# A change to a kernel

A Trainium2 kernel in raw Bass. Each change is traced through the code before it is run; then its result is given, and at the end why.

## The inputs

From the reference program:

~~~python
D_MODEL = 1024
BATCH = 1
SEQ = 512
DEPTH = 1
DEC_BATCH = 1
DEC_SEQ = 256
PAST_LEN = 128
SSM_EXPAND = 2
D_INNER = SSM_EXPAND * D_MODEL
SSM_HEAD_DIM = 64
SSM_HEADS = D_INNER // SSM_HEAD_DIM
SSM_GROUPS = 8
HEADS_PER_GROUP = SSM_HEADS // SSM_GROUPS
D_STATE = 128
CONV_K = 5
CHUNK = 128
CONV_CH = D_INNER + 2 * SSM_GROUPS * D_STATE
DT_MIN = 1e-3
DT_MAX = 1e-1
POOL_WIDTH = D_MODEL
POOL_WINDOWS = (2, 4, 8, 16)
POOL_GROUPS = len(POOL_WINDOWS)
POOL_GROUP_DIM = POOL_WIDTH // POOL_GROUPS
N_EXPERTS = 16
CAPACITY_FACTOR = 2
EXPERT_FF = 2816
EPS = 1e-6
IN_COLS = D_INNER + CONV_CH + 2 * SSM_HEADS + POOL_WIDTH + 2 * D_MODEL
kernel_name = "hybrid_ssd_pool_ec_encoder"
~~~

The reference program's inputs, by name, type and shape:

~~~text
x_prompt: float32 [1, 512, 1024]
x_sample: float32 [1, 256, 1024]
norm_mix_w: float32 [1, 1024]
w_in: float32 [1, 1024, 9280]
conv_w: float32 [1, 5, 4096]
conv_b: float32 [1, 4096]
dt_bias_f: float32 [1, 32]
dt_bias_b: float32 [1, 32]
a_log_f: float32 [1, 32]
a_log_b: float32 [1, 32]
d_skip: float32 [1, 32]
ssm_norm_w: float32 [1, 2048]
w_ssm_out: float32 [1, 2048, 1024]
w_pool: float32 [1, 4, 256, 256]
pool_scale: float32 [1, 1024]
w_o: float32 [1, 1024, 1024]
norm_ffn_w: float32 [1, 1024]
w_router: float32 [1, 1024, 16]
w_gate: float32 [1, 16, 1024, 2816]
w_up: float32 [1, 16, 1024, 2816]
w_down: float32 [1, 16, 2816, 1024]
norm_final_w: float32 [1024]
~~~

## The kernel

This version passes the check below. Parts that the changes do not touch are left out, as marked.

~~~python
from contextlib import ExitStack
import concourse.bass as bass
from concourse import mybir
F32 = mybir.dt.float32
F32R = mybir.dt.float32r
I32 = mybir.dt.int32
U32 = mybir.dt.uint32
ALU = mybir.AluOpType
ACT = mybir.ActivationFunctionType
AX_X = mybir.AxisListType.X
P = 128
D = 1024
KD = D // P
SEQS = (512, 256)
T = sum(SEQS)
NT = T // P
NTP = SEQS[0] // P
G = 8
H = 4
# ... lines 20 to 31 left out
LAST = (14, 15, 16, 17, 18, 19, "p3", 20, 21, "p2", 22, "p1", 23, "p0")
# ... lines 33 to 35 left out
E = 16
CAPS = tuple(2 * s // E for s in SEQS)
SLOTS = sum(CAPS)
ROWS = 32 + E
FT = 2816 // P
BLOCKS = (4, 4, 4, 4, 3, 3)
# ... lines 42 to 50 stand in the diff
EPS = 1e-6
ACUM, DT, DTDE, DS, DC = range(5)
LOG_TERMS = 9
DEC = 3
# ... lines 55 to 58 left out
def chunk_col(c):
    return c * P + (4 if c >= NTP else 0)
# ... lines 61 to 66 left out
class Steps:
    def __init__(self, eng, sem, base=0):
        self.eng, self.sem, self.base, self.n = eng, sem, base, 0
    def __call__(self, ins):
        ins.then_inc(self.sem, 1)
        self.n += 1
        self.eng.wait_ge(self.sem, self.base + self.n)
class Alloc:
    def __init__(self, nc, ctx, held=None, cleared=()):
        self.nc, self.ctx, self.held, self.cleared = nc, ctx, held or ctx, list(cleared)
    def sb(self, name, shape, dt=F32):
        return self.ctx.enter_context(self.nc.sbuf_tensor(name, shape, dt))
    def ps(self, name, shape):
        return self.ctx.enter_context(self.nc.psum_tensor(name, shape, F32))
    def sem(self, name):
        return self.cleared.pop() if self.cleared else self.held.enter_context(self.nc.semaphore(name))
    def sems(self, *names):
        return [self.sem(n) for n in names]
def load_part(sp, A, raw, s_raw, c):
    b, part = divmod(c, 3)
    e, i = divmod(b, NB)
    w = BLOCKS[i] * D
# ... lines 89 to 95 stand in the diff
        h_hi, h_lo, edge, pscale, nw, fo, raw, wx_hi, wx_lo = held
        with ExitStack() as scan:
            b = Alloc(nc, scan)
            room = b.sb("room", [P, 4 * 2 * POOL_IN])
# ... lines 100 to 103 left out
            with ExitStack() as first:
                e = Alloc(nc, first)
                x_rows = e.sb("x_rows", [P, NT, D])
# ... lines 107 to 135 left out
        with ExitStack() as proj:
            up_a = Alloc(nc, proj)
            gt = up_a.sb("g_tab", [P, 2, 3, T])
            y_hi, y_lo = [None] * G, [None] * G
            y_hi[G - 1], y_lo[G - 1], y_hi[G - 2] = (up_a.sb(n, [P, 2, T], F32R) for n in ("y_hi7", "y_lo7", "y_hi6"))
            pool_room = up_a.sb("pool_room", [P, 1216])
# ... lines 142 to 151 stand in the diff
        wo_hi_t, wo_lo_t = (a.sb(n, [P, KD - 2, D], F32R) for n in ("wo_hi", "wo_lo"))
        nffn = a.sb("nffn", [P, D])
        a.sb("rest", [P, (4864 - 4 * D - 4 * KD * E - 32 * 5) // 4])
        wo_raw57 = a.sb("wo_raw57", [P, 3, D])
        pblk = a.sb("pblk", [P, NT - NTP, ROWS])
        pt, left = (a.sb(n, [ROWS, SEQS[0]]) for n in ("pt", "left"))
        tops = a.sb("tops", [ROWS, CAPS[0]])
        place = a.sb("place", [ROWS, CAPS[0]], U32)
        picks = a.sb("picks", [ROWS, CAPS[0]])
        sel = a.sb("sel", [P, NT - NTP, P])
# ... lines 162 to 168 stand in the diff
        out_buf = (fo[:], yt[:].rearrange("p i n -> p (i n)"))
        pad = room[:, 0:2 * CONV_IN].rearrange("p (s n) -> p s n", s=2)
        th = room[:, 2 * CONV_IN:2 * CONV_IN + 2 * CONV_OUT].rearrange("p (s n) -> p s n", s=2)
# ... lines 172 to 180 left out
        off_banks = a.ps("off_banks", [P, 1024])
# ... lines 182 to 195 left out
        p_o = pp
        p_t = off_banks
        p_l = ptr_bank
        p_s = pdg_bank
        p_list = off_banks[0:CAPS[0], 512:512 + E]
        p_first = off_banks[:, 0:CAPS[1]]
        m_par, s_ysp, s_wh, s_wl = a.sems("m_par", "s_ysp", "s_wh", "s_wl")
        s_raw = a.sems("s_raw0", "s_raw1")
# ... lines 204 to 221 left out
        s_x, s_xa, s_h2 = (a.sems(f"{n}0", f"{n}1") for n in ("r_x", "r_xa", "r_h2"))
        m_c, m_n, m_pr, m_pr2, s_woh, s_wol, s_wrn, s_init = a.sems(
            "r_c", "r_n", "r_pr", "r_pr2", "r_woh", "r_wol", "r_wrn", "r_init")
        s_o, s_x2, s_sq2, s_rs2, s_h, s_t, s_ht, s_l, s_mx, s_nb, s_e, s_den, s_pr = a.sems(
            "r_o", "r_x2", "r_sq", "r_rs", "r_h", "r_t", "r_ht", "r_l", "r_mx", "r_nb", "r_e", "r_den", "r_prob")
        s_pb, s_pt, s_cp, s_ch, s_picks, s_ia, s_idx, s_sel = a.sems(
# ... lines 228 to 236 left out
        prepared = (*m_x, *m_xT, m_small, m_const, m_ident, m_nmix, s_wdn, s_rb, s_ssq, s_rstd, s_rows, s_hT, s_dt, s_dve, s_act, s_cum, s_cumT, s_copy,
# ... lines 238 to 257 left out
        def last_outputs(x):
            at = LAST.index(x)
# ... lines 260 to 264 left out
        def ssm_weight(n):
            return 8 * G - 2 + len(LAST) + n
# ... lines 267 to 305 left out
        def _(sp):
            def load_xT(k):
                sp.dma_start(hT[:, k], A["xT"][k]).then_inc(m_xT[k], 16)
# ... lines 309 to 311 left out
            for m in range(2):
                sp.dma_start(raw[:, m], A["w_x"][0, m]).then_inc(s_raw[m], 16)
            load_xT(1)
            load_xT(2)
            sp.dma_start(ident[:], A["ident"]).then_inc(m_ident, 16)
# ... lines 317 to 321 left out
            def load(n, src):
                if n >= 2:
                    sp.wait_ge(s_wl, n - 1)
                sp.dma_start(raw[:, n % 2, 0:width(n)], src).then_inc(s_raw[n % 2], 16)
# ... lines 326 to 360 left out
            for k in range(2, 5):
                sp.dma_start(wo_raw[k], A["w_o"][k]).then_inc(s_wo[k], 16)
# ... lines 363 to 365 left out
            for k in range(5, KD):
                sp.dma_start(wo_raw[k], A["w_o"][k]).then_inc(s_wo[k], 16)
            sp.wait_ge(s_ml, KD)
            for t in range(2):
# ... lines 370 to 375 stand in the diff
                    sp.dma_start(probs_of(0, NTP), prob[:, 0:NTP]).then_inc(m_pr, 16)
                sp.wait_ge(s_x2, t + 1)
                sp.dma_start(xa[t * P:(t + 1) * P, :], x2[:, t % 2, :]).then_inc(s_xa[t % 2], 16)
                if t + 2 < NT:
# ... lines 380 to 392 stand in the diff
                if not (is0(gs) and c < DEC):
                    pool.wait_ge(s_y, 6 * gs + (c - DEC + 1))
                elif c == 0:
                    pool.wait_ge(m_acs, 32)
                pool.dma_start(dec[:, c % DEC].rearrange("p d h l -> p (d h) l"),
                               acs[gs * 2 * H:(gs + 1) * 2 * H, c * P:(c + 1) * P].partition_broadcast(P))\
# ... lines 399 to 437 left out
            def load_y(g):
                pool.dma_start(y_lo[g][:].bitcast(F32), ys[g]).then_inc(s_yld[g], 16)
            def load_gates(i):
                if i >= 2:
                    pool.wait_ge(s_ml, i - 1)
                pool.dma_start(gt[:, i % 2], gx[i].rearrange("k p t -> p k t")).then_inc(s_gt[i % 2], 16)
            def load_up(n):
# ... lines 445 to 447 left out
                for lo, hi, at in ((0, SEQS[0], POOL_AT[0]), (SEQS[0], T, POOL_AT[1])):
                    pool.dma_start(up[n % 2][:, :, at:at + hi - lo],
                                   us[2 * q:2 * q + 2, :, lo:hi].rearrange("i p t -> p i t")).then_inc(m_up[n % 2], 16)
# ... lines 451 to 456 left out
            pool.tensor_tensor(wdt[:], wdt[:], nmix[:].unsqueeze(2).to_broadcast([P, KD, NH]), ALU.mult).then_inc(s_wdn, 1)
# ... lines 458 to 503 left out
            pool.tensor_tensor(wr[:], wr[:], nffn_c[:].unsqueeze(2).to_broadcast([P, KD, E]), ALU.mult).then_inc(s_wrn, 1)
            pool.wait_ge(s_proj, summed(2 * KD - 1))
            pool.sem_inc(s_go, 1)
            for sem in prepared:
                pool.sem_clear(sem)
            pool.memset(pblk[:], -1.0).then_inc(s_init, 1)
            pool.memset(sel[:], 0.0).then_inc(s_init, 1)
            for t in range(NT):
                pool.wait_ge(s_sq2, t + 1)
# ... lines 513 to 516 left out
        def _(act):
            def high(n):
                act.wait_ge(s_raw[n % 2], 16 * (n // 2 + 1))
                if before(n):
                    act.wait_ge(s_proj, before(n))
                act.activation(unit(n, 0), raw[:, n % 2, 0:width(n)], ACT.Copy).then_inc(s_wh, 1)
            def fill_out(k):
# ... lines 524 to 526 left out
                if k < 8:
                    act.activation(out_buf[out_slot(n)], pp[k % 2][:, 0:T], ACT.Copy).then_inc(s_fe, 1)
# ... lines 529 to 551 left out
            def pooled_high(n):
                act.wait_ge(s_pool, n + 1)
                act.wait_ge(s_proj, mapped_in(POOL_ORDER[n - 1], 1) if n else projected(G - 1, 5))
                act.activation(pl_hi, pooled[1 - POOL_ORDER[n] % 2], ACT.Copy).then_inc(s_ph, 1)
# ... lines 556 to 583 left out
            def rows(gs, c):
# ... lines 585 to 590 left out
                act.activation(btok[:, c, :], ptr[:, 2, :], ACT.Copy).then_inc(s_xb, 1)
# ... lines 592 to 601 left out
            def square(gs, c):
# ... lines 603 to 607 left out
                act.activation(sqj[:], y[:, c, :], ACT.Square, accum_out=ssq[:, c:c + 1]).then_inc(s_sq, 1)
            def y_out(gy, c):
# ... lines 610 to 614 left out
                if c % YT == YT - 1:
                    act.wait_ge(s_yte, 6 * gy + c + 1)
                    act.dma_start(ys[gy][:, :, (c + 1 - YT) * P:(c + 1) * P], yt[:]).then_inc(s_ysp, 16)
# ... lines 618 to 631 left out
            def merged_high(i):
                act.wait_ge(s_mg, i + 1)
                act.activation(h_hi[:, i, :], gt[:, i % 2, 0, :], ACT.Copy).then_inc(s_mh, 1)
# ... lines 635 to 695 left out
            def last(gs, gy):
# ... lines 697 to 797 left out
                high(ssm_weight(2 * KD))
                high(ssm_weight(2 * KD + 1))
# ... lines 800 to 804 left out
            def wo_high(k):
                act.wait_ge(s_wo[k], 16)
                act.activation(wo_hi[k], wo_raw[k], ACT.Copy).then_inc(s_woh, 1)
            def row_square(t):
# ... lines 809 to 815 stand in the diff
                    act.wait_ge(s_l, t - 1)
                act.activation(hhT[:, t % 2].rearrange("p k n -> p (k n)"), p_t[:], ACT.Copy).then_inc(s_ht, 1)
            def softmax_exp(t):
                act.wait_ge(s_nb, 1 if t < NTP else 2)
                act.activation(prob[:, t, :], p_l[:, t * E:(t + 1) * E], ACT.Exp, bias=mxl[:, t:t + 1],
                               scale=rstd_r[:, t:t + 1], accum_out=den[:, t:t + 1]).then_inc(s_e, 1)
            def sums_out(lo, hi):
                for d, sign in enumerate((1.0, -1.0)):
                    rows_d = slice(d * G * H, (d + 1) * G * H)
                    ins = act.activation(acT[rows_d, lo:hi].rearrange("r c l -> r (c l)"), p_T[rows_d, 0:(hi - lo) * P],
                                         ACT.Copy, scale=sign)
                ins.then_inc(s_copy, 1)
            act.dma_start(nmix[:], A["norm_mix"]).then_inc(m_nmix, 16)
            def first_high(k):
                act.wait_ge(m_xT[k], 16)
                act.activation(h_hi[:, k, :], hT[:, k, :], ACT.Copy, scale=nmix[:, k:k + 1]).then_inc(s_hh, 1)
            def input_square(c):
                act.wait_ge(m_x[c], 16)
                act.activation(x_rows[:, c, :], x_rows[:, c, :], ACT.Square, accum_out=ssq_x[:, c:c + 1]).then_inc(s_ssq, 1)
# ... lines 835 to 845 left out
            for i, (lo, hi) in enumerate(parts):
                act.wait_ge(s_rows, i + 1)
                act.activation(rb[:, lo:hi], p_bc[:, lo:hi], ACT.Copy).then_inc(s_rb, 1)
            for i, (k, lo, hi) in enumerate(shares):
                act.wait_ge(s_hT, i + 1)
                act.activation(h_hi[:, k, lo:hi], hn[:, k, lo:hi], ACT.Copy).then_inc(s_hh, 1)
# ... lines 852 to 905 left out
        def _(pe):
            def channels(g, j, part):
                if part == 0:
# ... lines 909 to 912 left out
                    pe.wait_ge(s_wl, weight(g, j) + 1)
                rows(j, weight(g, j), part)
            def rows(slot, n, part):
# ... lines 916 to 922 left out
            def fill(k, part):
                if part == 0:
# ... lines 925 to 930 left out
                    pe.wait_ge(s_wl, fill_weight(k) + 1)
                rows(k if k < EARLY else EARLY + last_outputs(k), fill_weight(k), part)
            def pool_map(n, i):
                q = POOL_ORDER[n]
                at = last_outputs(f"p{q}") + i
                pe.wait_ge(s_fe, EARLY + at - 1)
                pe.wait_ge(s_wl, pool_weight(q) + 1)
# ... lines 938 to 945 left out
            def gate_rows(g, c):
                j, part = (4, c) if c < NTP else (5, c - NTP)
                if part == 0:
# ... lines 949 to 952 left out
                    pe.wait_ge(s_wl, weight(g, 5) + 1)
# ... lines 954 to 1093 left out
            def scan_out(gs, i):
                pe.wait_ge(*((s_fe, EARLY + OUTPUTS - 1 + i) if i < 2 else (s_ga, i - 1)))
                for half in range(2):
                    n = 2 * i + half
                    pe.wait_ge(s_wl, ssm_weight(n) + 1)
# ... lines 1099 to 1112 left out
            def keep_warm_in_groups(n, rows, to):
                for _ in range(n):
                    for g in range(3):
                        pe.matmul(to[32 * g:32 * (g + 1), 0:384], ident[:, 32 * g:32 * (g + 1)], rows[:, 0:384],
                                  start=True, stop=True)
                    for i in range(3):
                        pe.matmul(to[96:P, i * P:(i + 1) * P], ident[:, 32 * i:32 * (i + 1)], rows[:, 384:512],
                                  start=True, stop=True)
            def rows_out(t, k0, k1):
                if k0 == 0:
                    pe.wait_ge(*((s_ga, KD - 1 + t) if t < 2 else (s_x2, t - 1)))
                for k in range(k0, k1):
                    pe.wait_ge(s_ml, k + 1)
                    pe.wait_ge(*((s_wl, ssm_weight(2 * KD + k) + 1) if k < 2 else (s_wol, k - 1)))
                    for n in range(2):
                        cols = slice(n * 512, (n + 1) * 512)
                        for i, (m, w) in enumerate(three(h_hi, h_lo, wo_hi, wo_lo)):
                            mm = pe.matmul(p_o[t % 2][:, cols], m[:, k, t * P:(t + 1) * P], w[k][:, cols],
                                           start=(k == 0 and i == 0), stop=(k == KD - 1 and i == 2))
                if k1 == KD:
                    mm.then_inc(s_o, 1)
            def route(t):
                pe.wait_ge(s_x2, t + 1)
                if t:
                    pe.wait_ge(s_ht, t)
# ... lines 1138 to 1140 left out
            def logits(t):
                pe.wait_ge(s_wrn, 1)
                pe.wait_ge(s_ht, t + 1)
                for k in range(KD):
                    mm = pe.matmul(p_l[:, t * E:(t + 1) * E], hhT[:, t % 2, k, :], wr[:, k, :],
                                   start=(k == 0), stop=(k == KD - 1))
                mm.then_inc(s_l, 1)
            def residual():
# ... lines 1149 to 1155 left out
                logits(0)
                route(1)
                rows_out(2, 2, 4)
                logits(1)
                rows_out(2, 4, KD)
                rows_out(3, 0, 2)
                route(2)
                rows_out(3, 2, 4)
                logits(2)
                rows_out(3, 4, KD)
                rows_out(4, 0, 2)
# ... lines 1167 to 1199 stand in the diff
                        for sem, count in waits(j):
                            pe.wait_ge(sem, count)
                    for n0, n1 in parts:
                        if lo <= n0 and n1 <= hi:
                            for i, (w, h) in enumerate(three(wx_hi, wx_lo, h_hi, h_lo)):
# ... lines 1205 to 1258 left out
        def _(dve):
            def low(n):
                dve.wait_ge(s_wh, n + 1)
                dve.tensor_tensor(unit(n, 1), raw[:, n % 2, 0:width(n)], unit(n, 0).bitcast(F32), ALU.subtract)\
                   .then_inc(s_wl, 1)
# ... lines 1264 to 1579 left out
            def wo_low(k):
                dve.wait_ge(s_woh, k - 1)
                dve.tensor_tensor(wo_lo[k], wo_raw[k], wo_hi[k].bitcast(F32), ALU.subtract).then_inc(s_wol, 1)
            def add(t):
                dve.wait_ge(s_x[t % 2], 16 * (t // 2 + 1))
                dve.wait_ge(s_o, t + 1)
                if t >= 2:
                    dve.wait_ge(s_xa[t % 2], 16 * (t // 2))
                    dve.wait_ge(s_sq2, t - 1)
                    dve.wait_ge(s_t, t - 1)
                    dve.wait_ge(s_h, t - 1)
                dve.tensor_tensor(x2[:, t % 2, :], p_o[t % 2][:], xin[:, t % 2, :], ALU.add).then_inc(s_x2, 1)
            def norm(t):
                dve.wait_ge(s_rs2, 2 * t + 2)
                dve.wait_ge(s_x2, t + 1)
                if t == 0:
                    dve.wait_ge(m_n, 32)
                if t >= 2:
                    dve.wait_ge(s_h2[t % 2], 16 * (t // 2))
                dve.scalar_tensor_tensor(out=hh[:, t % 2, :], in0=x2[:, t % 2, :], scalar=rstd_r[:, t:t + 1],
                                         in1=nffn[:], op0=ALU.mult, op1=ALU.mult).then_inc(s_h, 1)
            def softmax(part, between=None):
                lo, hi = (0, NTP) if part == 0 else (NTP, NT)
                dve.wait_ge(s_l, hi)
                dve.wait_ge(s_rs2, 2 * hi)
                dve.tensor_reduce(mxl[:, lo:hi], p_l[:, lo * E:hi * E].rearrange("p (t e) -> p t e", t=hi - lo),
                                  AX_X, ALU.max, negate=True).then_inc(s_mx, 1)
                dve.wait_ge(s_mx, part + 1)
                dve.tensor_tensor(mxl[:, lo:hi], mxl[:, lo:hi], rstd_r[:, lo:hi], ALU.mult).then_inc(s_nb, 1)
                if between:
                    between()
                dve.wait_ge(s_e, hi)
                dve.reciprocal(den[:, lo:hi], den[:, lo:hi]).then_inc(s_den, 1)
                dve.wait_ge(s_den, part + 1)
                if part:
                    dve.tensor_tensor(pblk[:, :, 32:ROWS], prob[:, lo:hi, :],
                                      den[:, lo:hi].unsqueeze(2).to_broadcast([P, hi - lo, E]), ALU.mult).then_inc(s_pb, 1)
                dve.tensor_tensor(prob[:, lo:hi, :], prob[:, lo:hi, :],
                                  den[:, lo:hi].unsqueeze(2).to_broadcast([P, hi - lo, E]), ALU.mult).then_inc(s_pr, 1)
            ch = Steps(dve, s_ch)
            def chosen(part):
                return ((slice(0, E), SEQS[0], CAPS[0]), (slice(32, ROWS), SEQS[1], CAPS[1]))[part]
            def values(part):
# ... lines 1623 to 1625 left out
                dve.tensor_copy(pt[r, 0:n], p_s[r, 0:n]).then_inc(s_cp, 1)
                dve.wait_ge(s_cp, part + 1)
            def top(part, i):
                r, n, _ = chosen(part)
                ch(dve.max(tops[r, 8 * i:8 * i + 8], (left if i else pt)[r, 0:n]))
            def found(part, i):
                r, n, _ = chosen(part)
                ch(dve.max_index(place[r, 8 * i:8 * i + 8], tops[r, 8 * i:8 * i + 8], (left if i else pt)[r, 0:n]))
            def dropped(part, i):
                r, n, _ = chosen(part)
                ch(dve.match_replace(left[r, 0:n], tops[r, 8 * i:8 * i + 8], (left if i else pt)[r, 0:n], -2.0))
            def best(part, i):
                top(part, i)
                found(part, i)
                if 8 * (i + 1) < chosen(part)[2]:
                    dropped(part, i)
# ... lines 1642 to 1650 stand in the diff
                add(1)
                norm(0)
                norm(1)
                add(2)
                norm(2)
                add(3)
                norm(3)
# ... lines 1658 to 1676 stand in the diff
                numbered(1)
                for t in range(NT - NTP):
                    dve.wait_ge(s_ia, 2)
                    dve.tensor_scalar(sel[:, t, 0:CAPS[1]], p_first, tok[:, t:t + 1], None, ALU.is_equal).then_inc(s_sel, 1)
                dve.wait_ge(s_ia, 3)
                dve.tensor_copy(idx[CAPS[0]:SLOTS, :], p_s[CAPS[0]:SLOTS, 256:256 + E]).then_inc(s_idx, 1)
# ... lines 1683 to 1777 left out
            dve.wait_ge(m_acs, 32)
            dve.wait_ge(s_head, 1)
            for g in range(1, G):
# ... lines 1781 to 1801 stand in the diff
        ye = a.sb("ye", [SLOTS, D])
        nfin = a.sb("nfin", [P, D])
        xg = a.sb("xg", [SLOTS, D])
        idx_o = a.sb("idx_o", [CAPS[1], 1], I32)
        ssq = a.sb("ssqf", [P, NT + 1])
        rstd = a.sb("rstdf", [P, NT + 1])
        places = [raw[(PARTS - 10 + i) % RAW][:, j * D:(j + 1) * D] for i in range(3) for j in range(4)]
        xf, of = places[0:NT], places[NT:2 * NT]
        gu_banks = a.ps("p_gu", [P, 1024])
        p_gu = [gu_banks[:, i * 512:(i + 1) * 512] for i in range(2)]
        p_h, p_z = (a.ps(n, [P, 512]) for n in ("p_h", "p_z"))
        p_x = a.ps("p_x", [P, 1024])
        p_y = a.ps("p_y", [P, 1024])
        s_raw = [*s_raw, *a.sems(*[f"e_raw{i}" for i in range(EARLY_RAW, RAW)])]
        s_gu, s_tg, s_sg, s_hid, s_hT, s_dn, s_ye, s_free = a.sems(
            "e_gu", "e_tg", "e_sg", "e_hid", "e_hT", "e_dn", "e_ye", "e_free")
        s_ig, s_is, s_g, s_xt, s_xc, s_sc, s_aff = a.sems("e_ig", "e_is", "e_g", "e_xt", "e_xc", "e_sc", "e_aff")
        s_go = a.sem("e_go")
        f_x = a.sems(*[f"f_x{t}" for t in range(NT)])
        f_n, f_io, f_off, f_g, f_y, f_row, f_rsq, f_fin, f_sq, f_rs, f_o, f_out, f_put = a.sems(
            "f_n", "f_io", "f_off", "f_g", "f_y", "f_row", "f_rsq", "f_fin", "f_sq", "f_rs", "f_o", "f_out", "f_put")
# ... lines 1823 to 1831 stand in the diff
            return FT * (b // NB) + sum(BLOCKS[:b % NB])
        def result_at(e):
            return GROUPS * NB * (e + 1)
        def tokens_at(e):
            return GROUPS * NB * (e - 1) + GROUPS * NB // 2
        def quad(q):
            return slice(32 * q, 32 * (q + 1))
# ... lines 1839 to 1841 left out
        y_last = [t[quad(3), 0:2 * P] for t in (p_y[:, 0:512], p_y[:, 512:1024], p_z)]
        LAST_AT = 6 * P
        SQUARES_AT = ROUNDS - 5
        NORMS_AT = ROUNDS - 4
        def listed(engine):
            for sem, count in mixed:
                engine.wait_ge(sem, count)
        @block.sync
        def _(sp):
            def load(c):
# ... lines 1852 to 1864 stand in the diff
                load(c)
            sp.wait_ge(s_gu, ROUNDS - 2 * GROUPS)
            sp.wait_ge(s_dn, tiles_to(NB * E - 3))
            sp.wait_ge(s_sc, 16 * (E - 1))
            for t in range(NT):
                sp.dma_start(xf[t], xa[t * P:(t + 1) * P, :]).then_inc(f_x[t], 16)
            for t in range(NT):
                out, row = (outs[0], t * P) if t < NTP else (outs[1], (t - NTP) * P)
                sp.wait_ge(f_o, t + 1)
                sp.dma_start(out[0, row:row + P, :], of[t]).then_inc(f_out, 16)
            sp.wait_ge(f_out, 16 * NT)
        @block.gpsimd
# ... lines 1877 to 1883 stand in the diff
            def affinity(e):
                pool.wait_ge(*((s_xt, e + 2) if e else (s_g, 32)))
                pool.tensor_copy(aff[:, e:e + 1], xe[:, D + e:D + e + 1]).then_inc(s_aff, 1)
                pool.wait_ge(s_aff, e + 1)
            def scatter(e):
                pool.tensor_copy(idx_s[:], idx[:, e:e + 1]).then_inc(s_is, 1)
# ... lines 1890 to 1892 left out
                pool.indirect_dma_start(xa, bass.IndirectOffsetOnAxis(ap=idx_s[:, 0:1], axis=0), ye[:], None,
                                        compute_op=ALU.add).then_inc(s_sc, 16)
                pool.wait_ge(s_sc, 16 * e + 16)
                pool.sem_inc(s_free, 1)
# ... lines 1897 to 1909 stand in the diff
            for e in range(E - 2):
                affinity(e + 1)
                gather(e + 2)
# ... lines 1913 to 1917 left out
            pool.indirect_dma_start(xg[:], None, xa, bass.IndirectOffsetOnAxis(ap=idx_g[:, 0:1], axis=0)).then_inc(f_g, 16)
# ... lines 1919 to 1937 left out
        def _(act):
            def gated(r):
                act.wait_ge(s_gu, r + 1)
# ... lines 1941 to 1944 left out
            def tokens(e):
                act.wait_ge(s_xt, e + 2)
                act.activation(tiles(xT[:, e % 2, :]), turned, ACT.Copy).then_inc(s_xc, 1)
            def result(e):
# ... lines 1949 to 1951 left out
                for g in range(GROUPS):
                    ins = act.activation(ye[quad(g), LAST_AT:D], y_last[g], ACT.Copy, scale=aff[quad(g), e:e + 1])
                ins.then_inc(s_ye, 1)
# ... lines 1955 to 1963 stand in the diff
                    if r == result_at(e):
                        result(e)
                for e in range(1, E):
# ... lines 1967 to 1972 left out
            act.activation(ye[:], xg[:], ACT.Square, accum_out=ssq[0:SLOTS, NT:NT + 1]).then_inc(f_rsq, 1)
        @block.vector
        def _(dve):
# ... lines 1976 to 1995 left out
            def summed(b):
# ... lines 1997 to 1999 left out
                rows = xg[:, b * 3 * P:(b + 1) * 3 * P]
                ins = dve.scalar_tensor_tensor(out=rows, in0=y_first[b][0:SLOTS, :], scalar=aff[:, E - 1:E], in1=rows,
                                               op0=ALU.mult, op1=ALU.add)
                for g in ((0, 1), (2,))[b]:
                    rows = xg[quad(g), LAST_AT:D]
                    ins = dve.scalar_tensor_tensor(out=rows, in0=y_last[g], scalar=aff[quad(g), E - 1:E], in1=rows,
                                                   op0=ALU.mult, op1=ALU.add)
                ins.then_inc(f_row, 1)
            def norm(t):
                dve.wait_ge(f_rs, 2 * t + 2)
# ... lines 2010 to 2018 stand in the diff
                    if r == result_at(e):
                        result(e)
                if 0 <= r - NORMS_AT < 3:
                    norm(2 * (r - NORMS_AT))
                    norm(2 * (r - NORMS_AT) + 1)
            summed(0)
            summed(1)
            for b in range(2):
                dve.wait_ge(f_rs, 2 * NT + 2)
                cols = slice(b * 512, (b + 1) * 512)
                dve.scalar_tensor_tensor(out=xg[:, cols], in0=xg[:, cols], scalar=rstd[0:SLOTS, NT:NT + 1],
                                         in1=nfin[0:SLOTS, cols], op0=ALU.mult, op1=ALU.mult).then_inc(f_fin, 1)
        @block.tensor
        def _(pe):
            def part(b, i):
                return raw[(3 * b + i) % RAW]
# ... lines 2035 to 2054 stand in the diff
                def hidden(g):
                    return hT[:, (GROUPS * b + g) % (2 * GROUPS), quad(i)]
                for g in range(GROUPS):
                    pe.matmul(y_first[half][quad(g), :], hidden(g), w[:, half * 3 * P:(half + 1) * 3 * P],
                              start=first, stop=last)
                for g in ((0, 1), (2,))[half]:
                    mm = pe.matmul(y_last[g], hidden(g), w[:, LAST_AT:D], start=first, stop=last)
                return mm
            def down(b, tiles):
                if b and b % NB == 0:
                    pe.wait_ge(s_ye, 2 * (b // NB))
                loaded(b, 2)
                pe.wait_ge(s_hT, GROUPS * (b + 1))
                for i in tiles:
                    added(b, i, 0)
                    added(b, i, 1).then_inc(s_dn, 1)
            def tokens(e):
                pe.wait_ge(s_g, 16 * e + 32)
                pe.wait_ge(s_xc, e + 1)
                for k in range(KD):
# ... lines 2075 to 2098 stand in the diff
                        tokens(e)
            b = NB * E - 1
            down(b - 1, range(BLOCKS[(b - 1) % NB]))
            down(b, range(BLOCKS[b % NB] - 1))
            for half in range(2):
                added(b, BLOCKS[b % NB] - 1, half).then_inc(f_y, 1)
def build(nc, A, outs):
    acs = nc.dram_tensor("acs", (G * 2 * H, T), F32).ap()
    ys = nc.dram_tensor("ys", (G, P, 2, T), F32).ap()
    us = nc.dram_tensor("us", (KD, P, T), F32).ap()
    gx = nc.dram_tensor("gx", (KD, 3, P, T), F32).ap()
    h2 = nc.dram_tensor("h2", (T, D + E), F32).ap()
    xa = nc.dram_tensor("xa", (T, D), F32).ap()
    with ExitStack() as signals, ExitStack() as ctx, nc.Block() as block:
        a = Alloc(nc, ctx, signals)
# ... lines 2114 to 2137 stand in the diff
    from concourse import mybir as _mybir
    from concourse.bass_utils import run_bass_kernel_spmd as _run
    w = {k: np.asarray(v) for k, v in inputs.items()}
    x = np.concatenate([w["x_prompt"][0], w["x_sample"][0]])
# ... lines 2142 to 2145 left out
    o_u, o_ga, o_gb = o_dt + NH, o_dt + NH + D, o_dt + NH + 2 * D
# ... lines 2147 to 2155 left out
    def tiles(a, off, n):
        return a[:, off:off + G * n * P].reshape(-1, G, n, P)
# ... lines 2158 to 2178 left out
    arrays = {
# ... lines 2180 to 2185 left out
        "w_x": np.concatenate([np.concatenate([xs, b, c], axis=3).transpose(2, 3, 0, 1, 4).reshape(G, 4, P, -1),
                               z.reshape(P, 2, KD // 2, G, GW).transpose(3, 1, 0, 2, 4).reshape(G, 2, P, -1)],
                              axis=1),
# ... lines 2189 to 2209 left out
    A = {k[3:]: nc.dram_tensor(k, v.shape, _mybir.dt.from_np(v.dtype), kind="ExternalInput").ap()
         for k, v in arrays.items()}
    outs = [nc.dram_tensor(f"out_{i}", (1, s, D), F32, kind="ExternalOutput").ap() for i, s in enumerate(SEQS)]
# ... lines 2213 to 2215 left out
~~~

## The check

Each version is built for the chip and then run in the instruction-level simulator with its race detector on. The run must end, and the outputs must be finite and agree with the reference within bounds. A version can fail by a data race, a semaphore race, a deadlock, NaN or inf, wrong values, a read of memory that it has not written, or a refusal by the build. The simulator fills memory that was never written with NaN and refuses most reads of bytes that still belong to an earlier tile.

## Change 1, to the kernel above

~~~diff
--- before.py
+++ after.py
@@ -42,9 +42,12 @@
 NB = len(BLOCKS)
 PARTS = 3 * NB * E
 EARLY_RAW = 3
-HELD_RAW = 4
+HELD_RAW = 5
+SLOT_ORDER = (4, 9, 0, 1, 2, 3, 8, 5, 7, 6)
 RAW = 10
 CW = max(BLOCKS) * D
+RAW_END = (RAW - 1) * CW
+FIRST_AT = (209760 - 19040 - 4 * (RAW - 1) * CW) // 4
 QUADS = 4
 GROUPS = SLOTS // 32
 ROUNDS = GROUPS * NB * E
@@ -89,7 +92,7 @@
     at = (3 * sum(BLOCKS[:i]) * D + part * w) * P
     src = A["w_e"][e:e + 1, at:at + w * P].rearrange("e (p n) -> p (e n)", p=P)
     sp.dma_start(raw[c % RAW][:, 0:w], src).then_inc(s_raw[c % RAW], 16)
-def mixer(nc, block, signals, A, cst, acs, ys, us, gx, h2, xa, prob, idx, held, e_raw, s_eraw):
+def mixer(nc, block, signals, A, cst, acs, ys, us, gx, h2, xa, prob, idx, idx_p, held, e_raw, s_eraw):
     with ExitStack() as ctx:
         a = Alloc(nc, ctx, signals)
         ident, tri_f, tri_b, ones, neg_half = cst
@@ -142,10 +145,10 @@
             y_lo[G - 2] = up_a.sb("y_lo6", [P, 2, T], F32R)
             for g in range(G - 2):
                 y_hi[g], y_lo[g] = (up_a.sb(f"{n}{g}", [P, 2, T], F32R) for n in ("y_hi", "y_lo"))
+        a.sb("slot_end", [P, 1192])
         rows_t = a.sb("rows", [P, KD * T])
+        a.sb("hole", [P, 856])
         hhT = a.sb("hhT", [P, 2, KD, P])
-        sq = a.sb("sq2", [P, D])
-        wo_raw4 = a.sb("wo_raw4", [P, 1, D])
         wr = a.sb("wr", [P, KD, E])
         nffn_c = a.sb("nffn_c", [P, KD])
         mxl, den, ssq_r, rstd_r = (a.sb(n, [P, NT]) for n in ("mxl", "den", "ssq2", "rstd2"))
@@ -162,7 +165,9 @@
         tok = a.sb("tok", [P, 8])
         a.sb("gap", [P, (12320 - 4 * (NT - NTP) * P - 32) // 4])
         wo_raw23 = a.sb("wo_raw23", [P, 2, D])
-        wo_raw = [None, None, wo_raw23[:, 0], wo_raw23[:, 1], wo_raw4[:, 0], *(wo_raw57[:, i] for i in range(3))]
+        sq = wo_raw57[:, 0]
+        wo_raw = [None, None, wo_raw23[:, 0], wo_raw23[:, 1],
+                  hhT[:, 1].rearrange("p k n -> p (k n)"), *(wo_raw57[:, i] for i in range(3))]
         wo_hi, wo_lo = ([w[:, 0], w[:, 1], *(t[:, k] for k in range(KD - 2))]
                         for w, t in ((wx_hi, wo_hi_t), (wx_lo, wo_lo_t)))
         xin, x2, hh = (rows_t[:, i * 2 * D:(i + 1) * 2 * D].rearrange("p (s n) -> p s n", s=2) for i in range(3))
@@ -370,6 +375,10 @@
                 sp.dma_start(xin[:, t, :], A["x"][t]).then_inc(s_x[t], 16)
             sp.dma_start(tok[:, 0:NT - NTP], A["tok"]).then_inc(m_n, 16)
             sp.dma_start(nffn[:], A["norm_ffn"].partition_broadcast(P)).then_inc(m_n, 16)
+            sp.wait_ge(s_wl, ssm_weight(2 * KD + 1) + 1)
+            load_part(sp, A, e_raw, s_eraw, 0)
+            sp.wait_ge(s_wol, 2)
+            load_part(sp, A, e_raw, s_eraw, 1)
             for t in range(NT):
                 if t == NT - 1:
                     sp.wait_ge(s_pr, 1)
@@ -380,13 +389,15 @@
                     sp.dma_start(xin[:, t % 2, :], A["x"][t + 2]).then_inc(s_x[t % 2], 16)
                 if t == NT - 1:
                     sp.wait_ge(s_o, NT)
-                    load_part(sp, A, e_raw, s_eraw, 0)
-                    load_part(sp, A, e_raw, s_eraw, 1)
+                    load_part(sp, A, e_raw, s_eraw, 2)
+                if t < NTP:
+                    sp.wait_ge(s_h, t + 1)
+                    sp.dma_start(h2[t * P:(t + 1) * P, 0:D], hh[:, t % 2, :]).then_inc(s_h2[t % 2], 16)
+            for t in range(NTP, NT):
                 sp.wait_ge(s_h, t + 1)
                 sp.dma_start(h2[t * P:(t + 1) * P, 0:D], hh[:, t % 2, :]).then_inc(s_h2[t % 2], 16)
             sp.wait_ge(s_pr, 2)
             sp.dma_start(probs_of(NTP, NT), prob[:, NTP:NT]).then_inc(m_pr2, 16)
-            load_part(sp, A, e_raw, s_eraw, 2)
         @block.gpsimd
         def _(pool):
             def load_bc(gs, c):
@@ -809,7 +820,7 @@
                 act.wait_ge(s_x2, t + 1)
                 if t:
                     act.wait_ge(s_sq2, t)
-                act.activation(sq[:], x2[:, t % 2, :], ACT.Square, accum_out=ssq_r[:, t:t + 1]).then_inc(s_sq2, 1)
+                act.activation(sq, x2[:, t % 2, :], ACT.Square, accum_out=ssq_r[:, t:t + 1]).then_inc(s_sq2, 1)
             def row_turned(t):
                 act.wait_ge(s_t, t + 1)
                 if t > 1:
@@ -1167,33 +1178,30 @@
                 route(3)
                 rows_out(4, 2, 4)
                 logits(3)
-                rows_out(4, 4, 7)
+                rows_out(4, 4, 6)
                 pe.wait_ge(s_pr, 1)
                 for b in range(NTP):
                     mm = pe.transpose(p_s[0:E, b * P:(b + 1) * P], prob[:, b, :], ident[:])
                 mm.then_inc(s_pt, 1)
-                rows_out(4, 7, KD)
+                rows_out(4, 6, KD)
                 rows_out(5, 0, 2)
                 route(4)
                 rows_out(5, 2, 4)
                 logits(4)
                 rows_out(5, 4, KD)
+                keep_warm_in_groups(3, x2[:, 0], p_o[0])
                 route(5)
-                logits(5)
+                keep_warm_in_groups(2, x2[:, 0], p_o[0])
                 pe.wait_ge(s_picks, 1)
                 pe.transpose(p_list, picks[0:E, :], ident[0:E, 0:E]).then_inc(s_ia, 1)
+                logits(5)
+                keep_warm_in_groups(6, x2[:, 0], p_o[0])
                 pe.wait_ge(s_cp, 1)
                 pe.wait_ge(s_pb, 1)
                 for b in range(NT - NTP):
                     mm = pe.transpose(p_s[0:ROWS, b * P:(b + 1) * P], pblk[:, b, :], ident[:])
                 mm.then_inc(s_pt, 1)
-                pe.wait_ge(s_h, NT - 1)
-                keep_warm_in_groups(5, hh[:, 0], p_o[0])
-                pe.wait_ge(s_picks, 2)
-                pe.matmul(p_first, ident[32:ROWS, 32:33].to_broadcast([E, P]), picks[32:ROWS, 0:CAPS[1]],
-                          start=True, stop=True).then_inc(s_ia, 1)
-                pe.matmul(p_s[CAPS[0]:SLOTS, 256:256 + E], picks[32:ROWS, 0:CAPS[1]], ident[32:ROWS, 32:ROWS],
-                          start=True, stop=True).then_inc(s_ia, 1)
+                keep_warm_in_groups(2, x2[:, 0], p_o[0])
             def pair(j0, lo, hi, k, waits):
                 for j in (j0, j0 + 1):
                     if k == 0 and lo == 0:
@@ -1642,9 +1650,7 @@
             def numbered(part):
                 r, _, cap = chosen(part)
                 dve.tensor_scalar(picks[r, 0:cap], place[r, 0:cap], float(part * SEQS[0]), None, ALU.add).then_inc(s_picks, 1)
-            def listed_and_normed():
-                dve.wait_ge(s_ia, 1)
-                dve.tensor_copy(idx[0:CAPS[0], :], p_list).then_inc(s_idx, 1)
+            def last_normed():
                 norm(5)
             def residual():
                 add(0)
@@ -1658,19 +1664,23 @@
                 softmax(0)
                 values(0)
                 best(0, 0)
+                top(0, 1)
+                found(0, 1)
                 add(4)
-                best(0, 1)
-                norm(4)
-                for i in range(2, 5):
+                dropped(0, 1)
+                for i in range(2, 6):
                     best(0, i)
-                top(0, 5)
+                top(0, 6)
+                found(0, 6)
                 add(5)
-                found(0, 5)
-                dropped(0, 5)
-                best(0, 6)
+                dropped(0, 6)
                 best(0, 7)
                 numbered(0)
-                softmax(1, listed_and_normed)
+                dve.wait_ge(s_ia, 1)
+                dve.tensor_copy(idx_p[:], p_list[:, 0:1]).then_inc(s_idx, 1)
+                dve.tensor_copy(idx[0:CAPS[0], :], p_list).then_inc(s_idx, 1)
+                norm(4)
+                softmax(1, last_normed)
                 values(1)
                 for i in range(CAPS[1] // 8):
                     best(1, i)
@@ -1781,21 +1791,19 @@
                 both(g, g - 1)
             last(G - 1)
             residual()
-        return (prepared, (*((sem, 16 * NT // 2) for sem in (*s_xa, *s_h2)), (s_idx, 2), (m_pr, 16), (m_pr2, 16)),
-                (*((sem, 16 * NTP // 2) for sem in s_h2), (m_pr, 16), (s_idx, 1)), (hh, sel, s_h, s_sel))
-def experts(nc, block, signals, cleared, mixed, prompted, picked, A, cst, raw, s_raw, h2, xa, idx, outs):
+        return (prepared, (*((sem, 16 * NT // 2) for sem in (*s_xa, *s_h2)), (s_idx, 3), (m_pr, 16), (m_pr2, 16)),
+                (*((sem, 16 * NTP // 2) for sem in s_h2), (m_pr, 16), (s_idx, 1), (s_o, NT)),
+                (hh, sel, picks, p_first, p_s, s_h, s_sel, s_picks, s_ia, s_xa, s_h2))
+def experts(nc, block, signals, cleared, mixed, prompted, picked, A, cst, raw, s_raw, h2, xa, idx, idx_p, outs):
     with ExitStack() as ctx:
         a = Alloc(nc, ctx, signals, cleared)
         ident, neg_half = cst[0], cst[4]
-        more = a.sb("more", [P, RAW - HELD_RAW, CW])
-        raw = [*raw, *(more[:, i] for i in (3, 4, 5, 0, 1, 2))]
-        a.sb("between", [P, 2048])
+        a.sb("slots", [P, RAW_END])
         idx_g = a.sb("idx_g", [SLOTS, 1], I32)
         idx_s = a.sb("idx_s", [SLOTS, 1], I32)
         aff = a.sb("aff", [SLOTS, E])
         xe = a.sb("xe", [SLOTS, D + E])
         xT = a.sb("xT", [P, 2, KD * SLOTS])
-        a.sb("lists", [P, KD * SLOTS * 2])
         tg = a.sb("tg", [P, 2, P])
         hid = a.sb("hid", [P, 2, P])
         hT = a.sb("hidT", [P, 2 * GROUPS, P])
@@ -1823,9 +1831,9 @@
         def tiles(ap):
             return ap.rearrange("p (k s) -> p k s", k=KD)
         turned = p_x[:].rearrange("p (k s) -> p k s", k=KD)[:, :, 0:SLOTS]
-        hh_rows, sel, s_h, s_sel = picked
-        lists = ((0, CAPS[0], p_h[:, 0:KD * CAPS[0]].rearrange("p (k s) -> p k s", k=KD)),
-                 (CAPS[0], SLOTS, gu_banks[:].rearrange("p (k s) -> p k s", k=KD)))
+        hh_rows, sel, picks, p_first, p_s, s_h, s_sel, s_picks, s_ia, s_xa, s_h2 = picked
+        prompt_rows = p_h[:, 0:KD * CAPS[0]].rearrange("p (k s) -> p k s", k=KD)
+        chosen_rows = p_z[:, 0:2 * P]
         def wide(r):
             return 32 * BLOCKS[r // GROUPS % NB]
         def tiles_to(b):
@@ -1852,13 +1860,17 @@
                 b, part = divmod(c - RAW, 3)
                 sp.wait_ge(*((s_gu, GROUPS * (b + 1)) if part < 2 else (s_dn, tiles_to(b + 1))))
                 load_part(sp, A, raw, s_raw, c)
-            load_part(sp, A, raw, s_raw, 3)
-            listed(sp)
-            for c in range(4, 7):
+            sp.wait_ge(s_g, 16)
+            for c in range(3, 7):
                 load_part(sp, A, raw, s_raw, c)
             sp.wait_ge(s_xt, 1)
-            for c in range(7, RAW):
+            for sem in s_xa:
+                sp.wait_ge(sem, 16 * NT // 2)
+            for c in range(7, 9):
                 load_part(sp, A, raw, s_raw, c)
+            sp.wait_ge(s_xt, 2)
+            listed(sp)
+            load_part(sp, A, raw, s_raw, 9)
             sp.dma_start(nfin[:], A["norm_final"].partition_broadcast(P)).then_inc(f_n, 16)
             sp.dma_start(idx_o[:], idx[CAPS[0]:SLOTS, E - 1:E]).then_inc(f_io, 16)
             for c in range(RAW, PARTS):
@@ -1877,7 +1889,7 @@
         def _(pool):
             def gather(e):
                 pool.tensor_copy(idx_g[:], idx[:, e:e + 1]).then_inc(s_ig, 1)
-                pool.wait_ge(s_ig, e + 2)
+                pool.wait_ge(s_ig, e + 1)
                 pool.sem_inc(s_go, 1)
                 pool.indirect_dma_start(xe[:], None, h2, bass.IndirectOffsetOnAxis(ap=idx_g[:, 0:1], axis=0))\
                     .then_inc(s_g, 16)
@@ -1897,13 +1909,11 @@
             for sem, count in prompted:
                 pool.wait_ge(sem, count)
             pool.sem_inc(s_free, 1)
-            pool.tensor_copy(idx_g[0:CAPS[0], :], idx[0:CAPS[0], 0:1]).then_inc(s_ig, 1)
-            pool.wait_ge(s_ig, 1)
             pool.sem_inc(s_go, 1)
             pool.indirect_dma_start(xe[0:CAPS[0], :], None, h2[0:SEQS[0], :],
-                                    bass.IndirectOffsetOnAxis(ap=idx_g[0:CAPS[0], 0:1], axis=0)).then_inc(s_g, 16)
+                                    bass.IndirectOffsetOnAxis(ap=idx_p[:, 0:1], axis=0)).then_inc(s_g, 16)
             listed(pool)
-            pool.wait_ge(s_xt, 2)
+            pool.wait_ge(s_xt, 1)
             gather(0)
             affinity(0)
             gather(1)
@@ -1955,9 +1965,8 @@
             def square(t):
                 act.wait_ge(f_x[t], 16)
                 act.activation(of[t], xf[t], ACT.Square, accum_out=ssq[:, t:t + 1]).then_inc(f_sq, 1)
-            lo, hi, at = lists[1]
             act.wait_ge(s_xt, 1)
-            act.activation(tiles(xT[:, 0, :])[:, :, lo:hi], at[:, :, 0:hi - lo], ACT.Copy).then_inc(s_xc, 1)
+            act.activation(tiles(xT[:, 0, :])[:, :, 0:CAPS[0]], prompt_rows, ACT.Copy).then_inc(s_xc, 1)
             for r in range(ROUNDS):
                 gated(r)
                 for e in range(E - 1):
@@ -2010,9 +2019,9 @@
                 dve.wait_ge(f_n, 16)
                 dve.scalar_tensor_tensor(out=of[t], in0=xf[t], scalar=rstd[:, t:t + 1], in1=nfin[:],
                                          op0=ALU.mult, op1=ALU.mult).then_inc(f_o, 1)
-            lo, hi, at = lists[0]
             dve.wait_ge(s_xt, 2)
-            dve.tensor_copy(tiles(xT[:, 0, :])[:, :, lo:hi], at).then_inc(s_xc, 1)
+            dve.transpose(tiles(xT[:, 0, :])[:, :, CAPS[0]:SLOTS], chosen_rows.rearrange("p (k s) -> p k s", k=KD))\
+                .then_inc(s_xc, 1)
             for r in range(ROUNDS):
                 gated(r)
                 for e in range(E - 1):
@@ -2035,20 +2044,23 @@
             def loaded(b, i):
                 c = 3 * b + i
                 pe.wait_ge(s_raw[c % RAW], 16 * (c // RAW + 1))
-            def gate_up(b, g):
+            def gate_up(b, g, k0=0, k1=KD):
                 r, e, w = GROUPS * b + g, b // NB, 2 * wide(GROUPS * b)
                 if r >= 2:
                     pe.wait_ge(s_hid, r - 1)
-                if g == 0 and b % NB == 0:
+                if r == 0:
+                    pe.wait_ge(s_xc, 1)
+                if g == (0 if e else 2) and b % NB == 0:
                     pe.wait_ge(s_xc, e + 2)
-                for k in range(KD):
+                for k in range(k0, k1):
                     if g == 0 and k % (KD // 2) == 0:
                         loaded(b, k // (KD // 2))
                     for q in range(QUADS):
                         at = (k % (KD // 2) * QUADS + q) * w
                         mm = pe.matmul(p_gu[r % 2][quad(q), 0:w], xT[:, e % 2, k * SLOTS + 32 * g:k * SLOTS + 32 * (g + 1)],
                                        part(b, k // (KD // 2))[:, at:at + w], start=(k == 0), stop=(k == KD - 1))
-                mm.then_inc(s_gu, 1)
+                if k1 == KD:
+                    mm.then_inc(s_gu, 1)
             def added(b, i, half):
                 first, last = (b % NB == 0 and i == 0), (b % NB == NB - 1 and i == BLOCKS[b % NB] - 1)
                 w = part(b, 2)[:, i * D:(i + 1) * D]
@@ -2075,24 +2087,37 @@
                     mm = pe.transpose(turned[:, k, :], xe[:, k * P:(k + 1) * P],
                                       ident[0:SLOTS, 0:SLOTS])
                 mm.then_inc(s_xt, 1)
+            def sample_lists():
+                pe.wait_ge(s_picks, 2)
+                pe.matmul(p_first, ident[32:ROWS, 32:33].to_broadcast([E, P]), picks[32:ROWS, 0:CAPS[1]],
+                          start=True, stop=True).then_inc(s_ia, 1)
+                pe.matmul(p_s[CAPS[0]:SLOTS, 256:256 + E], picks[32:ROWS, 0:CAPS[1]], ident[32:ROWS, 32:ROWS],
+                          start=True, stop=True).then_inc(s_ia, 1)
             def chosen():
-                for k in range(KD):
-                    for t in range(NT - NTP):
-                        mm = pe.matmul(lists[1][2][:, k, :], hh_rows[:, t, k * P:(k + 1) * P], sel[:, t, :],
+                pe.wait_ge(s_h, NT)
+                pe.wait_ge(s_sel, NT - NTP)
+                for t in range(NT - NTP):
+                    rows = hh_rows[:, t, :].rearrange("p (k q s) -> p k q s", q=QUADS, s=32)
+                    for q in range(QUADS):
+                        mm = pe.matmul(chosen_rows[quad(q), :], sel[:, t, 0:CAPS[1]], rows[:, :, q, :],
                                        start=(t == 0), stop=(t == NT - NTP - 1))
-                return mm
-            pe.wait_ge(s_h, NT)
-            pe.wait_ge(s_sel, NT - NTP)
-            chosen().then_inc(s_xt, 1)
+                mm.then_inc(s_xt, 1)
             pe.wait_ge(s_g, 16)
             for k in range(KD):
-                mm = pe.transpose(lists[0][2][:, k, :], xe[0:CAPS[0], k * P:(k + 1) * P], ident[0:CAPS[0], 0:CAPS[0]])
+                mm = pe.transpose(prompt_rows[:, k, :], xe[0:CAPS[0], k * P:(k + 1) * P], ident[0:CAPS[0], 0:CAPS[0]])
             mm.then_inc(s_xt, 1)
+            gate_up(0, 0)
+            gate_up(0, 1, 0, KD // 2)
+            sample_lists()
+            gate_up(0, 1, KD // 2, KD)
+            chosen()
             for b in range(NB * E):
-                gate_up(b, 0)
+                if b:
+                    gate_up(b, 0)
                 if b and b < NB * E - 1:
                     down(b - 1, range(BLOCKS[(b - 1) % NB]))
-                gate_up(b, 1)
+                if b:
+                    gate_up(b, 1)
                 gate_up(b, 2)
                 for e in range(1, E):
                     if GROUPS * b + 3 == tokens_at(e):
@@ -2114,24 +2139,30 @@
         cst = [a.sb(n, [P, P]) for n in ("ident", "tri_f", "tri_b", "ones")] + [a.sb("neg_half", [P, NT])]
         idx = a.sb("idx", [SLOTS, E], I32)
         prob = a.sb("prob", [P, NT, E])
+        idx_p = a.sb("idx_p", [CAPS[0], 1], I32)
         with ExitStack() as early:
             f = Alloc(nc, early)
             h_hi, h_lo = (f.sb(n, [P, KD, T], F32R) for n in ("h_hi", "h_lo"))
+            wx_hi, wx_lo = (f.sb(n, [P, 2, KD * P], F32R) for n in ("wx_hi", "wx_lo"))
             edge = f.sb("edge", [P, NQ, WINDOWS[-1]])
             pscale = f.sb("pscale", [P, KD])
             nw = f.sb("nw", [P, 2 * G])
             fo = f.sb("fo", [P, T])
             w_raw = f.sb("w_raw", [P, 2, KD * P])
-            wx_hi, wx_lo = (f.sb(n, [P, 2, KD * P], F32R) for n in ("wx_hi", "wx_lo"))
             held = (h_hi, h_lo, edge, pscale, nw, fo, w_raw, wx_hi, wx_lo)
             held_size = 4 * (2 * KD * T + NQ * WINDOWS[-1] + KD + 2 * G + T + 6 * KD * P)
-        raw_t = a.sb("raw", [P, HELD_RAW, CW])
-        raw = [raw_t[:, i] for i in range(HELD_RAW)]
+        with ExitStack() as slots:
+            f = Alloc(nc, slots)
+            raw_t = f.sb("raw", [P, RAW - 1, CW])
+            f.sb("to_first", [P, FIRST_AT])
+            first_t = f.sb("raw_first", [P, CW])
+            at = [*(raw_t[:, i] for i in range(RAW - 1)), first_t[:]]
+            raw = [at[i] for i in SLOT_ORDER]
         s_raw = a.sems(*[f"e_raw{i}" for i in range(EARLY_RAW)])
         with ExitStack() as behind:
-            Alloc(nc, behind).sb("behind", [P, held_size // 4 - HELD_RAW * CW])
-            cleared, mixed, prompted, picked = mixer(nc, block, signals, A, cst, acs, ys, us, gx, h2, xa, prob, idx, held, raw, s_raw)
-        experts(nc, block, signals, cleared, mixed, prompted, picked, A, cst, raw, s_raw, h2, xa, idx, outs)
+            Alloc(nc, behind).sb("behind", [P, held_size // 4])
+            cleared, mixed, prompted, picked = mixer(nc, block, signals, A, cst, acs, ys, us, gx, h2, xa, prob, idx, idx_p, held, raw, s_raw)
+        experts(nc, block, signals, cleared, mixed, prompted, picked, A, cst, raw, s_raw, h2, xa, idx, idx_p, outs)
 def kernel(**inputs):
     import numpy as np
     import concourse.bacc as _bacc
~~~

### Trace

1. The hunks in order.
 - Constants: `HELD_RAW` 5, `SLOT_ORDER`, `RAW_END`, `FIRST_AT`.
 - `mixer` gains `idx_p`. SBUF layout: `slot_end` and `hole` are added, and `sq2` and `wo_raw4` become aliases of `wo_raw57[:, 0]` and `hhT[:, 1]`.
 - sync: weight parts 0 and 1 load earlier, part 2 loads after `s_o`, and the h2 stores of tiles 4 and 5 move behind the loop.
 - scalar: `sq` is now a view.
 - tensor: the tail of `residual` is reordered. The `p_list` transpose comes before `logits(5)`, warm-up matmuls read `x2`, and the sample-list matmuls move out.
 - vector: `add(4)`, `norm(4)` and `add(5)` move, and `idx_p` is written.
 - `experts`: buffers, waits, `prompt_rows` in `p_h`, `chosen_rows` in `p_z`, `gate_up` split, a DVE transpose, new gather waits.
 - `build`: `idx_p`, reordered held tensors, the ten slots.

2. SBUF addresses, relative to the end of `idx_p`. `h_hi` and `h_lo` take 49152 bytes, and `wx_hi` and `wx_lo` reach 65536. If `edge` is 256 bytes, the rest of the held tensors end at 77152, and `slot_end` (4768) reaches 81920 = 5 × 16384. `rows` ends at 106496, `hole` at 109920, `hhT` at 118112. The tensors after it keep their old places: `wo_hi` starts at 118784, `tok` ends at 190720, `gap` ends at 201984, `wo_raw23` ends at 210176. The prefix grows by one 32-byte slot for `idx_p`, giving about 2560 + 210176 = 212736 against about 212,800. It fits, by these sums.

3. Does part 0 overwrite live bytes? It takes slot 4, bytes 65536 to 81920: `edge`, `pscale`, `nw`, `fo`, `w_raw` and the head of the old `gt`. Its issue follows `sp.wait_ge(s_ml, KD)` and `sp.wait_ge(s_wl, ssm_weight(2 * KD + 1) + 1)`, so the gate tables and the last weight unit have been read. Part 1 takes slot 9, bytes 190720 to 207104: `gap`, all of `wo_raw23[:, 0]` and a quarter of `wo_raw23[:, 1]`. `s_wol` ≥ 2 means `wo_low(2)` and `wo_low(3)` are done, and each waited for its `wo_high`. Part 2 on `h_hi` waits for `s_o` 6. These close.

4. Do the aliases hold? `hhT[:, 1]` is first written by `row_turned(1)`, after `s_t` 2, after `add(1)`, after `rows_out(0)`, which waited `s_wol` up to 6. `sq` overlays `wo_raw[5]`, and `row_square(0)` waits `s_x2` 1 behind the same chain. Closed by those waits.

5. Deadlock in the moved vector work? `add(4)` needs `s_h` 3, and norms 0 to 3 precede it. `add(5)` needs `s_h` 4, also present. `norm(4)` needs `s_h2[0]` 32, from the stores of tiles 0 and 2, which sync issues inside the loop. Sync at t = 4 and 5 no longer waits `s_h`, so it reaches `s_o` 6 without needing `norm(4)`. No cycle there.

6. The reordered tail on tensor. The new order is `route(5)`, `keep_warm_in_groups(2, x2[:, 0], p_o[0])`, `pe.wait_ge(s_picks, 1)`, `pe.transpose(p_list, picks[0:E, :], ...)`, then `logits(5)`. Before, `logits(5)` stood in front of the `p_list` transpose, and its `pe.wait_ge(s_ht, t + 1)` made PE wait for `s_ht` 6. What shares memory with `p_list`? `p_t = off_banks` and `p_list = off_banks[0:CAPS[0], 512:512 + E]`. So `p_list` is partitions 0 to 63, columns 512 to 527, of the second bank of `p_t`.

7. Who still reads `p_t` at that point? `row_turned(5)` on scalar waits `s_t` 6 and runs `act.activation(hhT[:, t % 2]..., p_t[:], ACT.Copy).then_inc(s_ht, 1)`, a read of all 1024 columns, including 512 to 527. `route(5)` produces those columns. Is the transpose ordered after this read by any other path? Its only new wait is `s_picks` 1.

8. Follow `s_picks` 1 back. `numbered(0)` is on vector, after `add(5)`, `dropped(0, 6)` and `best(0, 7)`. Those steps wait through `ch` on `s_ch`, vector's own counter. `add(5)` waits `s_x` , `s_o` 6, `s_xa`, `s_sq2` 4, `s_t` 4 and `s_h` 4; none involves `s_ht` 6 or `s_t` 6. `softmax(0)`, earlier, waits `s_e` 4, and scalar had not then been able to run `row_turned(5)`, because `route(5)` needs `s_x2` 6 from `add(5)`. So no path from scalar's last read of `p_t` reaches `s_picks` 1.

9. Could program order or the warm-up matmuls stand in? They write `p_o[0]` and only spend PE time. The PSUM page of the Trainium skill states that a TensorE write and a ScalarE access on one bank and quadrant collide unless software orders them, even on disjoint columns; here the very bytes overlap. `logits(5)` waits `s_ht` 6 only after the transpose has been issued. The left-out body of `route` lies before that transpose and cannot wait for a read of its own result. The read and the write are unordered; if the write came first, sixteen columns of tile 5's turned rows would be replaced.

10. The warm-up matmuls themselves: `x2[:, 0]` holds tile 4, and `route(4)` waited `s_x2` 5, so `add(4)` has finished reading `p_o[0]`. Tile 5 uses slot 1. Closed.

11. The expert start. The prompt gather is issued after `s_idx` 1 and `s_o` 6; `s_g` 16 releases the transposes into `p_h`, which give `s_xt` 1, and scalar copies to `xT`, giving `s_xc` 1. `gate_up(0, 0)` and the first half of `gate_up(0, 1)` need parts 0 and 1 and `s_xc` 1. `sample_lists` gives `s_ia` 2 and 3, vector fills `sel`, `chosen` gives `s_xt` 2, and the DVE transpose raises `s_xc` to 2, which `gate_up(0, 2)` awaits. No cycle. `gather(0)` expects `s_ig` 1, matching the removed increment. Slot 5 waits `s_xa` 48 twice and `s_xt` 1, after sync's own `s_h` 6; slot 6 waits `listed`.

12. Weighing: layout, early loads and counters close on their waits. The overlap of `p_list` with scalar's read of `p_t` for tile 5 has no ordering on any schedule, and it is reached before the expert stage. The forecast is that the race detector reports that pair as a PSUM data race; altered logits would be only a possible consequence.

Verdict before the run: it fails with a data race (chance of passing: 9 in 100).

### Result

The version failed with a data race.

~~~text
PsumBankConflict: PSUM bank conflict (core 0): PE WRITE(off_banks) and the earlier Activation READ(off_banks) both use PSUM bank 7, partitions 0-31, and nothing orders them: the earlier instruction is Activation instruction #835 and engine PE is only synchronized with Activation instructions through #833.
Prior Instruction I-2778 : ACT Activation wait:S[r_l]>=4 out=[dt.float32@hhT_set+1024:[[2048, 128], [1, 1024]]] in=[dt.float32@off_banks_set:[[1024, 128], [1, 1024]], 0, 1, 0] func=ActivationFunctionType.Copy  update:S[r_ht]++1
Current Instruction I-9336 :  PE Matmult wait:S[c_picks]>=1 out=[dt.float32@off_banks_set+512:[[1024, 64], [1, 16]]] in=[dt.float32@ident_set:[[128, 16], [1, 16]], dt.float32@picks_set:[[64, 16], [1, 64]]] start_tensor_calc=True stop_tensor_calc=True is_transpose=True tile_size=(32, 64) tile_position=(0, 0)  update:S[c_ia]++1
~~~

## Trying a fix

Steps 6 to 9 found this: I-2778 is `row_turned(5)` reading `off_banks` (waits `r_l` 4, raises `r_ht`), and I-9336 is the `p_list` transpose, waiting only `c_picks` 1, on bank 7. The repair must supply `s_ht` 6 before that transpose.

~~~diff
--- before.py
+++ after.py
@@ -1193,4 +1193,5 @@
                 route(5)
                 keep_warm_in_groups(2, x2[:, 0], p_o[0])
+                pe.wait_ge(s_ht, NT)
                 pe.wait_ge(s_picks, 1)
                 pe.transpose(p_list, picks[0:E, :], ident[0:E, 0:E]).then_inc(s_ia, 1)
~~~

`s_ht` reaches 6 when scalar has finished its last read of `p_t`, so the transpose follows it. That read needs `s_t` 6 from `route(5)` and `s_l` 4 from `logits(3)`, both issued earlier on tensor, so no cycle arises. No counter or space changes, and the new order stays. The risk is a later fault in the expert start, such as the overlaid slots, the DVE transpose or the shared `s_xc`, which this run never reached. Chance of passing: 77 in 100.

The patched version passed the check.

The pass confirms that ordering the `p_list` transpose after `row_turned(5)` removes the reported race, and the check found no second fault behind it; the patched version was not run on a chip. The patch cures the fault. It gives up the overlap of the transpose with that read and keeps the new order, in which `logits(5)` next waits for the same count. The other hunks passed only together, so none is proven alone.

## Why change 1 failed

The rule that decides the case is from the PSUM page of the Trainium skill: accesses by two engines to one bank and quadrant must be ordered by semaphore. Before the change, `logits(5)` stood in front of the transpose, and its `pe.wait_ge(s_ht, t + 1)` held PE for `s_ht` 6. By that page a chip does not arbitrate: an overlap in time raises an error and can give wrong data. How often the timing overlaps was not measured.

The trace in hindsight. Steps 6 to 8 decided it and hold: they place `p_list` in `p_t`, see which wait `logits(5)` had carried, and follow `s_picks` back without meeting scalar's last read.

Step 2 rested on a guessed `edge` of 256 bytes, and steps 7 and 9 touch on the left-out body of `route`. The patched version passes with one wait added, so in the simulator neither the layout and early loads of steps 2 to 4 nor the waits of steps 5, 10 and 11 hid a second fault.

To carry over. When a PE write is moved ahead of another PE step, list the semaphore waits that step carried, and check whether one of them ordered the write against another engine's read or write of the same PSUM bank and quadrant, which an aliasing view, as here, can hide.
